# A change to a kernel

A Trainium2 kernel in raw Bass. Each change is traced through the code before it is run; then its result is given, and at the end why.

## The inputs

From the reference program:

~~~python
D_MODEL = 1024
BATCH = 1
SEQ = 512
DEPTH = 2
N_EVEN = (DEPTH + 1) // 2
N_ODD = DEPTH // 2
D_FF = 2816
POOL_WINDOWS = (2, 4, 8, 16)
POOL_GROUPS = len(POOL_WINDOWS)
POOL_DIM = D_MODEL // 2
POOL_GROUP_DIM = POOL_DIM // POOL_GROUPS
MLA_HEADS = 8
QK_NOPE_DIM = D_MODEL // 16
QK_ROPE_DIM = D_MODEL // 32
QK_HEAD_DIM = QK_NOPE_DIM + QK_ROPE_DIM
V_HEAD_DIM = D_MODEL // 16
Q_LORA_RANK = 3 * D_MODEL // 8
KV_LORA_RANK = D_MODEL // 4
ROPE_THETA = 10000.0
Q_BLOCK = 128
MIX_IN_EVEN = POOL_DIM + Q_LORA_RANK + KV_LORA_RANK + QK_ROPE_DIM
MIX_OUT_EVEN = POOL_DIM + MLA_HEADS * V_HEAD_DIM
CONV_DIM = D_MODEL
CONV_WIDTH = 3
NORM_EPS = 1e-6
DEPTH_2 = 1
MIX_WIDTH = D_MODEL
FNET_WIDTH = MIX_WIDTH // 2
FNET_GROUPS = 4
FNET_GROUP_DIM = FNET_WIDTH // FNET_GROUPS
HEAD_DIM = 64
N_Q_HEADS = (MIX_WIDTH - FNET_WIDTH) // HEAD_DIM
N_KV_HEADS = 2
GQA_GROUP = N_Q_HEADS // N_KV_HEADS
ATTN_WIDTH = N_Q_HEADS * HEAD_DIM
KV_WIDTH = N_KV_HEADS * HEAD_DIM
GRID_W = 64
def setup_inputs(seed=0):
    out = dict(first_inputs(seed))
    for name, value in second_inputs(seed + 1).items():
        if name != "x":
            out[name + "_2"] = value
    return out
def setup_inputs(seed=0):
    import zlib
    import numpy as np
    out = dict(_drawn_inputs(seed))
    spreads = {}
    factors = {'a_q_a_norm': 8.0,
     'a_kv_a_norm': 5.697,
     'a_q_head_norm': 8.0,
     'a_k_head_norm': 8.0,
     'ffn1_norm_2': 4.35,
     'mix_norm_2': 3.957,
     'fnet_b_2': 29.45,
     'q_norm_2': 8.0,
     'k_norm_2': 8.0,
     'ffn2_norm_2': 4.732}
    for name, (base, spread) in spreads.items():
        noise = np.random.default_rng([zlib.crc32(name.encode()), seed]).standard_normal(out[name].shape)
        drawn = base * np.exp(spread * noise) if base else spread * noise
        out[name] = __import__('jax').numpy.asarray(drawn.astype(out[name].dtype))
    for name, factor in factors.items():
        out[name] = (out[name] * factor).astype(out[name].dtype)
    return out
~~~

## The kernel

This version passes the check below. Parts that the changes do not touch are left out, as marked.

~~~python
from collections import namedtuple
from contextlib import ExitStack
import numpy as np
import concourse.bass as bass
from concourse import mybir
from concourse.alu_op_type import AluOpType as ALU
F = mybir.dt.float32
R = mybir.dt.float32r
ACT = mybir.ActivationFunctionType
AX = mybir.AxisListType.X
T = 512
D = 1024
KT = D // 128
EPS = 1e-6
CAP = 1024
N_RAW = 8
N_RING = 4
PLAIN = (0, 1, 2)
# ... lines 19 to 24 left out
Load = namedtuple("Load", "moves width nk slot before")
Unit = namedtuple("Unit", "width nk slot before ahead source sum")
# ... lines 27 to 39 left out
class Event:
    def __init__(self, sem):
        self.sem, self.n, self.value = sem, 0, {}
    def up(self, *names):
        self.n += 1
        self.also(*names)
        return self.sem
    def also(self, *names):
        for name in names:
            self.value[name] = self.n
class Waits:
    def __init__(self, e, counting):
        self.e, self.counting, self.seen = e, counting, {}
    def wait_ge(self, event, name):
        if name is HERE:
            value = event.n
        elif isinstance(name, int):
            value = name
        elif self.counting:
            value = event.value.get(name, 1)
        else:
            value = event.value[name]
        if value > self.seen.get(event, 0):
            self.seen[event] = value
            self.e.wait_ge(event.sem, value)
class Counting:
    def wait_ge(self, *a, **k):
        return self
    def then_inc(self, *a, **k):
        return self
    matmul = transpose = activation = tensor_tensor = scalar_tensor_tensor = tensor_scalar = wait_ge
    tensor_reduce = reciprocal = memset = dma_start = wait_ge
def bc(ap, axis, shape):
    return ap.unsqueeze(axis).to_broadcast(shape)
def rows_of(w, k0, k1, n0, n1):
    return w[k0:k1, n0:n1].rearrange("(k p) n -> p k n", p=min(128, k1 - k0))
def chunks(w, k0, k1, n0, n1, per=None):
    n = n1 - n0
    per = per or min(4, CAP // n)
    got = []
    for k in range(k0, k1, per * 128):
        top = min(k1, k + per * 128)
        full, rest = divmod(top - k, 128)
        cut = k + full * 128
        assert rest in (0, 64)
        moves = [(0, (0, n), 0, rows_of(w, k, cut, n0, n1))] if full else []
        if rest:
            moves += [(row, (0, n), full, rows_of(w, cut, top, n0, n1)) for row in (0, 64)]
        got.append((moves, n, full + (rest > 0)))
    return got
def chunks_down(w, f):
    return [c for n0, n1, per in DOWN for c in chunks(w, 0, f, 128 * n0, 128 * n1, per)]
def chunks_rest(wg, wu, parts):
    f = wg.shape[1]
    n = f - GROUPED
    return [([(0, (0, n), 0, rows_of(wg, k0, k1, GROUPED, f)), (0, (n, 2 * n), 0, rows_of(wu, k0, k1, GROUPED, f))],
             2 * n, (k1 - k0) // 128) for k0, k1 in parts]
def chunks_ffn(s, wg, wu, wd):
    got = chunks_rest(wg, wu, FIRST if s == 1 else REST)
    for n0 in range(0, GROUPED, 512):
        blocks = {}
        for kh in range(2):
            for name, w, k0 in (("B11", wg, 0), ("B12", wu, 0), ("B21", wg, 512), ("B22", wu, 512)):
                k = k0 + 256 * kh
                blocks[name, kh] = ([(0, (0, 512), 0, rows_of(w, k, k + 256, n0, n0 + 512))], 512, 2)
        got.append((s, n0 == 0, blocks))
    down = chunks_down(wd, wg.shape[1])
    down[4], down[5] = down[5], down[4]
    return got + down
LOADS = (("B11", 0), ("B12", 0), ("B11", 1), ("B12", 1), ("B22", 0), ("B22", 1), ("B21", 0), ("B21", 1))
UNITS = ("B11", "t1", "t2", "t3", "t4", "B21", "B22")
# ... lines 111 to 117 stand in the diff
    holder, ring = {}, {}
    free_at = {r: -1.0 for r in range(N_RAW)}
    sums, adds = {}, {}
    def load(chunk, allowed, last):
        r = min(allowed, key=lambda slot: (free_at[slot], slot))
        loads.append(Load(*chunk, r, holder.get(r)))
        holder[r], free_at[r] = len(loads) - 1, last
        release.append(last)
        return len(loads) - 1
    def unit(width, nk, allowed, ahead, source, total=None):
        r = min(allowed, key=lambda slot: (ring.get(slot, -1), slot))
        units.append(Unit(width, nk, r, ring.get(r), ahead, source, total))
        ring[r] = len(units) - 1
    for c in stream:
        u = len(units)
        if not isinstance(c[2], dict):
            n = load(c, PLAIN if u >= len(FIRST) else range(N_RAW), u)
            unit(c[1], c[2], PLAIN, 2, ("raw", n))
            continue
        s, first, blocks = c
        group_loads.setdefault(s, []).append(len(loads))
        if first and s in AFTER_MIXER:
            for r in range(len(PLAIN), N_RAW):
                holder[r], free_at[r] = ("end", s - 1) if s == 6 else ("out", s - 1, 7), u - 4.0
        raw = {}
        for name, kh in (sorted(LOADS, key=lambda part: UNITS.index(part[0]) if part[0] in UNITS[0:1] else LAST_USE[part[0]])
                         if first else LOADS):
            last = u + LAST_USE[name] + kh + (2 if first and name == "B12" else 0)
            raw[name, kh] = load(blocks[name, kh], range(N_RAW), last)
        for name in UNITS:
            for kh in range(2):
# ... lines 149 to 155 stand in the diff
                    adds.setdefault(s, []).append(len(units))
                elif total:
                    sums.setdefault(len(units) - (1 if first else 2), []).append(len(units))
                unit(512, 2, range(N_RING), 3, source, total)
    return loads, units, release, sums, adds, group_loads
def weight_stream(a):
    got = []
    got += chunks_ffn(1, a["ffn1_w_gate"][0], a["ffn1_w_up"][0], a["ffn1_w_down"][0])
    wi = a["a_w_in"][0]
    for n0, n1 in ((0, 256), (256, 512), (896, 1024), (1024, 1184), (512, 768), (768, 896)):
        got += chunks(wi, 0, D, n0, n1, 8 if n1 - n0 == 128 else 4)
    got += chunks(a["a_w_pool"][0].rearrange("g c d -> (g c) d"), 0, 512, 0, 128)
    for n0 in (0, 512):
        got += chunks(a["a_w_kv_up"][0], 0, 256, n0, n0 + 512)
    got += chunks(a["a_w_q_up"][0], 0, 384, 0, 288)
    got += chunks(a["a_w_out"][0], 0, 512, 0, 256)
    for n0, n1 in ((288, 576), (576, 768)):
        got += chunks(a["a_w_q_up"][0], 0, 384, n0, n1)
    for k0 in (0, 512):
        for n0 in range(256 if k0 == 0 else 0, D, 256):
            got += chunks(a["a_w_out"][0], k0, k0 + 512, n0, n0 + 256)
    for s, w, l in ((3, "ffn2", 0), (4, "ffn1", 1)):
        got += chunks_ffn(s, a[w + "_w_gate"][l], a[w + "_w_up"][l], a[w + "_w_down"][l])
    for m in range(KT):
        for part in (1, 2, 0):
            n0 = part * D + m * 128
            got += chunks(a["c_w_in"][0], 0, D, n0, n0 + 128, 8)
    got += chunks_down(a["c_w_out"][0], D)
    got += chunks_ffn(6, a["ffn2_w_gate"][1], a["ffn2_w_up"][1], a["ffn2_w_down"][1])
    got += chunks_ffn(7, a["ffn1_w_gate_2"], a["ffn1_w_up_2"], a["ffn1_w_down_2"])
    for n0, n1 in ((1024, 1280), (512, 1024), (0, 256), (256, 512)):
        got += chunks(a["w_in_2"], 0, D, n0, n1)
    got += chunks(a["dft_c"], 0, 128, 0, 256)
    got += chunks(a["dft_t"], 0, T, 0, T)
    got += chunks(a["fnet_w_2"].rearrange("g c d -> (g c) d"), 0, 512, 0, 128)
    for k0 in (0, 512):
        for n0 in range(0, D, 256):
            got += chunks(a["w_out_2"], k0, k0 + 512, n0, n0 + 256)
    got += chunks_ffn(9, a["ffn2_w_gate_2"], a["ffn2_w_up_2"], a["ffn2_w_down_2"])
    return got
def build(nc, a, out):
    ctx = ExitStack()
    with ctx:
        def sem(name):
            return ctx.enter_context(nc.semaphore(name))
        place = [nc.sbuf_base]
        def sb(name, shape, dt):
            size = 4 * int(np.prod(shape[1:]))
            at = -(-(place[0] - 128) // 256) * 256 + 128 if size >= 512 else -(-place[0] // 32) * 32
            place[0] = at + size
            return nc.alloc_sbuf_tensor_at(name, shape, dt, offset=at)
        mm, whi, act, wlo, dve, pool = (Event(sem(n)) for n in ("mm", "whi", "act", "wlo", "dve", "pool"))
# ... lines 208 to 214 stand in the diff
        Xl = sb("Xl", [128, KT, T], R)
        raw = [sb(f"raw{i}", [128, CAP], F) for i in PLAIN]
        wh = [sb(f"wh{i}", [128, CAP], R) for i in PLAIN]
        wl = [sb(f"wl{i}", [128, CAP], R) for i in PLAIN]
        par = sb("par", [128, NCOLS], F)
        spare = sb("spare", [128, 1], F)
        gain0 = sb("gain0", [128, KT], F)
        ones = sb("ones", [128, 128], F)
        identR = sb("identR", [128, 128], R)
        onesR = sb("onesR", [128, 128], R)
        maskR = sb("maskR", [128, 128], R)
        half = sb("half", [128, 32], F)
        rb_at = -(-(place[0] - 128) // 256) * 256 + 128
        rb = [sb(f"rb{i}", [128, T], F) for i in range(2)]
        sq_at = -(-(place[0] - 128) // 256) * 256 + 128
        sq = [sb(f"sq{i}", [128, T], F) for i in range(2)]
        acc_at = -(-(place[0] - 128) // 256) * 256 + 128
        acc = [sb(f"acc{i}", [128, T], F) for i in range(2)]
        diag_at = place[0]
        diag = sb("diag", [128, 2, T], R)
        r4h = sb("r4h", [128, 4], R)
        r4l = sb("r4l", [128, 4], R)
        small = [sb(f"small{i}", [128, 4], F) for i in range(2)]
        r4 = [sb(f"r4{i}", [128, 4], F) for i in range(2)]
        pairs = [ctx.enter_context(nc.psum_tensor(f"pair{i}", [128, 2, 512], F)) for i in range(4)]
        banks = [pairs[i // 2][:, i % 2, :] for i in range(8)]
        stage_base = place[0]
        def scope():
            place[0] = stage_base
        def col(name, i=0, n=1):
            c = COLS[name][0] + i
            return par[:, c:c + n]
        ident = col("ident", 0, 128)
        loads, units, release, sums_before, adds, group_loads = plan(weight_stream(a))
        stage_at = -(-(stage_base - 128) // 256) * 256 + 128
        def at(name, shape, dt, offset):
            return nc.alloc_sbuf_tensor_at(name, shape, dt, offset=stage_at + offset)
        H = at("H", [128, 22, 4, 128], F, 0)
        Hrest = at("Hrest", [128, 4, 256], F, 20 * 2048)
        Qf = [at(f"Qf{j}", [128, 4, 256], F, 16384 + 4096 * j) for j in range(3)]
        Hl = at("Hl", [128, 22, T], R, 0)
        Sf = [at(f"Sf{j}", [128, 4, 256], F, 4096 * j) for j in range(4)]
        Sh = [at(f"Sh{j}", [128, 4, 256], R, 45056 + 8192 * j) for j in range(4)]
        Sl = [at(f"Sl{j}", [128, 4, 256], R, 49152 + 8192 * j) for j in range(4)]
        part = [at(f"part{j}", [128, CAP], F, 77824 + 4096 * j) for j in range(2)]
        totals = part
        wh.append(at("wh3", [128, CAP], R, 86016))
        wl.append(at("wl3", [128, CAP], R, 90112))
        raw += [at(f"raw{i}", [128, CAP], F, 94208 + 4096 * (i - 3)) for i in range(3, N_RAW)]
        Hh0, Hh16, Hh20 = at("Hh0", [128, 16, T], R, 45056), at("Hh16", [128, 4, T], R, 77824), at("Hh20", [128, 2, T], R, 86016)
        fin = at("fin", [128, KT, T], F, 94208)
# ... lines 266 to 289 left out
        def source_of(n):
            where, i = units[n].source
            return (raw[loads[i].slot] if where == "raw" else part[i])[:, 0:units[n].nk * units[n].width]
        def part_of(n, bufs):
            return bufs[units[n].slot][:, 0:units[n].nk * units[n].width]
        def views(n):
            return [part_of(n, b).rearrange("p (k n) -> p k n", n=units[n].width) for b in (wh, wl)]
# ... lines 297 to 346 left out
        class Mixer:
            def __init__(self, s, causal, ahead, early, converts, P, tiles, stats):
                self.s, self.causal, self.ahead, self.early, self.converts = s, causal, ahead, early, converts
# ... lines 350 to 358 left out
            def early_at(self, k, when):
                t = (k - when) // 4 + self.early
                return t if (k - when) % 4 == 0 and self.early <= t < KT else None
# ... lines 362 to 414 left out
        def tensor_program(e, w):
# ... lines 416 to 418 left out
            def take(b, name):
                before, held[b] = held.get(b), name
                for event in (act, dve):
                    if ("read", before) in event.value:
                        w.wait_ge(event, ("read", before))
                return banks[b]
            def chunk():
# ... lines 426 to 430 left out
                return n, h, l, units[n].nk
# ... lines 432 to 442 left out
            def proj(outs, widths, kt, hi, lo, ready, hooks):
                into = [take(*o) for o in outs]
                k = 0
                while k < kt:
                    n, h, l, nk = chunk()
                    for kk in range(nk):
                        last = k + kk == kt - 1
                        ready(k + kk)
                        for m, wd in enumerate(widths):
                            sl = slice(sum(widths[0:m]), sum(widths[0:m + 1]))
# ... lines 453 to 467 left out
            def squares_summed(b, name, buf, source, at=0):
                bank = take(b, name)
                w.wait_ge(dve, source)
# ... lines 471 to 484 left out
            def residual(s, tile_bank, hi, lo, kt, ready):
                for t0, t1, _ in DOWN:
                    proj([(tile_bank(t), ("down", s, t)) for t in range(t0, t1)], [128] * (t1 - t0), kt, hi, lo, ready, None)
# ... lines 488 to 578 left out
            def ffn(s):
# ... lines 580 to 596 left out
                mm.also(("xused", s))
                half = last_block(s) < 128
                for t0, t1, _ in DOWN if s < 9 else DOWN[0:-1]:
                    into = [take(down_bank(s, t), ("down", s, t)) for t in range(t0, t1)]
                    order = list(FIRST_PASS if t0 == 0 else range(22))
                    while order:
                        u, h, l, nk = chunk()
                        for kk in range(nk):
                            first = len(order) == 22
# ... lines 606 to 609 left out
                            for i, bank in enumerate(into):
# ... lines 611 to 616 left out
                                else:
                                    mm3(bank[:, :], h[:, kk, sl], l[:, kk, sl], Hh(k), Hl[:, k, :], first, last, *names)
# ... lines 619 to 663 left out
            def attention(m, prepare, fill):
# ... lines 665 to 700 left out
                def turn_block(k):
                    n = m.cols(k)
                    P = m.P[k % len(m.P)]
                    event = pool if m.causal or k % 4 < 3 else act
                    w.wait_ge(event, ("weights", s, k))
                    turn(ring[0].take(("turn", s, k)), ("turn", s, k), [P[:, c * 128:(c + 1) * 128] for c in range(n // 128)])
                def start(k):
# ... lines 708 to 710 left out
                    if m.causal and 2 <= k <= m.early:
# ... lines 712 to 722 left out
                mm.also(("ahead", s))
# ... lines 724 to 755 left out
            def mixer_mla(s):
# ... lines 757 to 765 left out
                mm.also(("xused", s))
# ... lines 767 to 833 left out
            def mixer_conv(s):
# ... lines 835 to 839 left out
                mm.also(("xused", s))
# ... lines 841 to 844 left out
            def mixer_fnet(s):
# ... lines 846 to 868 left out
                mm.also(("xused", s))
# ... lines 870 to 882 left out
                mm.also(("chan", s))
# ... lines 884 to 892 left out
                w.wait_ge(pool, ("keys", s))
                for p in range(2):
                    turn(4 + p, ("kt", s, p), [gktm[:, t, p].rearrange("p a b -> p (a b)") for t in range(4)])
                over = [chunk() for _ in range(2)]
                def over_tokens(g):
                    bank = take(g, ("seq", s, g))
                    w.wait_ge(act, ("chan", s, g))
                    w.wait_ge(dve, ("chan", s, g))
                    for j in range(4):
                        n, h, l, _ = over[j // 2]
                        names = [("seq", s, g)] if j == 3 else []
                        if g == 3 and j % 2:
                            names.append(("used", n))
                        mm3(bank[:, :], gABh[:, g, j, :], gABl[:, g, j, :], h[:, j % 2, :], l[:, j % 2, :], j == 0, j == 3,
                            *names)
                over_tokens(0)
                turn_queries(6, 0)
                turn_queries(7, 1)
                over_tokens(1)
                over_tokens(2)
                ring[0] = BankRing((6, 7, 4, 5, 0, 1, 2, 3))
                def later():
                    over_tokens(3)
                    n, h, l, _ = chunk()
                    for g in range(4):
                        name = ("mixed", s, g)
                        bank = take(ring[0].take(name), name)
                        w.wait_ge(act, ("seq", s, g))
                        w.wait_ge(dve, ("seq", s, g))
                        mm3(bank[:, :], h[:, g, :], l[:, g, :], gRB[:, g, :], gRB[:, 4 + g, :], True, True, name,
                            *([("used", n)] if g == 3 else []))
                        yield
                    for g in range(4):
                        ring[0].free(("mixed", s, g))
                        yield
                    first_half(s, 0)
                    yield
                    yield
                    yield
                    ring[0].free(("half", s, 0))
                attention(mB, prepare, later())
            for s in range(1, 10):
                {2: mixer_mla, 5: mixer_conv, 8: mixer_fnet}.get(s, ffn)(s)
                mm.also(("end", s))
            assert used[0] == len(units), (used, len(units))
        def scalar_program(e, w):
            act.n = whi.n = 0
            split, used, squares = [0], [0], [0]
            def high():
                n = split[0]
                if n == len(units):
# ... lines 944 to 950 stand in the diff
                    i = units[n].source[1]
                    w.wait_ge(raw_in[loads[i].slot], ("w", i))
                if units[n].before is not None:
                    w.wait_ge(mm, ("used", units[n].before))
                e.activation(part_of(n, wh), source_of(n), ACT.Copy).then_inc(whi.up(("w", n)), 1)
            def use(chunks=1):
                for _ in range(chunks):
                    used[0] += 1
                    while split[0] < len(units) and split[0] - units[split[0]].ahead < used[0]:
                        high()
            def square(src, dst=None, scale=1.0, view=lambda b: b[:, :]):
                if dst is None:
                    c = squares[0]
                    squares[0] += 1
                    if c >= 2:
                        w.wait_ge(dve, ("summed", c - 2))
                    e.activation(view(sq[c % 2]), src, ACT.Square, scale=scale).then_inc(act.up(("square", c)), 1)
                else:
                    e.activation(dst, src, ACT.Square).then_inc(act.up(), 1)
            def x_square(s, t):
                if t == 0 and s >= 2:
                    w.wait_ge(mm, ("stat", s - 1))
                square(X[:, t, :], acc[s % 2][:, :] if t == 0 else None)
            def x_high(s, t, gain, *free):
                w.wait_ge(dve, ("x", s, t))
                w.wait_ge(par_in, 16)
                w.wait_ge(mm, free)
                e.activation(Xh[:, t, :], X[:, t, :], ACT.Copy, scale=col(gain, t)).then_inc(act.up(("xh", s, t)), 1)
            def copy(dst, src, *names, scale=1.0):
                e.activation(dst, src, ACT.Copy, scale=scale).then_inc(act.up(*names), 1)
            def factors(s, b=7):
                w.wait_ge(mm, ("rb", s))
                copy(rb[s % 2][:, :], banks[b][:, :], ("rb", s), ("read", ("rb", s)))
            def begin_ffn(s):
                if s in (3, 9):
                    w.wait_ge(mm, ("out", s - 1, 7))
                else:
                    begin(s)
            def begin(s):
                for event in (mm, act, dve, pool):
                    if s > 1:
                        w.wait_ge(event, ("end", s - 1))
            def residual(s, kt, gain):
                for t0, t1, per in DOWN if s < 9 else DOWN[0:-1]:
                    if t0 > 0 or s == 5:
                        use(-(-kt // per))
                    for t in range(t0, t1):
                        if gain:
                            x_high(s, t, gain, "xused", s)
                        w.wait_ge(dve, ("x", s, t))
                        x_square(s, t)
# ... lines 1002 to 1020 left out
            def ffn(s):
# ... lines 1022 to 1032 left out
                for k in range(4):
                    copy(Qf[0][:, k, :], X[:, k, 0:256], ("first half", s), scale=gain_of(s, k))
# ... lines 1035 to 1141 left out
            def mixer_mla(s):
# ... lines 1143 to 1151 left out
                def latent(n):
# ... lines 1153 to 1157 left out
                    act.also(("zsq", s, n))
# ... lines 1159 to 1296 left out
                                 bias=col("fb", g)).then_inc(act.up(("ch", s, g)), 1)
                def later():
                    for _ in range(3):
                        yield
                    weighed(3)
                    use()
                    mixed(0)
                    mixed(1)
                    yield
                    mixed(2)
                    mixed(3)
                    for _ in range(7):
                        yield
                attention(mB, prepare, later())
                mixer_out(s, "ffn2_2")
            w.wait_ge(pool, "ones")
            copy(spare[:, :], ones[:, 0:1])
            w.wait_ge(gain_in, 16)
            for t in range(KT):
                w.wait_ge(x_in[t], 16)
                copy(Xh[:, t, :], X[:, t, :], ("xh", 0, t), scale=gain0[:, t:t + 1])
                for k in {2: (0, 1, 2), 7: (3, 4)}.get(t, ()):
                    x_square(0, k)
                if t in (0, 1, 2, 4, 6):
                    high()
            def constants():
                w.wait_ge(par_in, 16)
                copy(identR[:, :], ident)
                w.wait_ge(pool, "ones")
                copy(onesR[:, :], ones[:, :], "ones")
                copy(maskR[:, :], col("mask", 0, 128), "mask")
            for s in range(1, 10):
                {2: mixer_mla, 5: mixer_conv, 8: mixer_fnet}.get(s, ffn)(s)
                act.also(("end", s))
            use(3)
            for part, (q0, q1) in enumerate(HALVES):
                w.wait_ge(dve, ("x", 9, 7, part))
                e.activation(fsq[:, q0:q1], X[:, 7, q0:q1], ACT.Square).then_inc(act.up(("fsq", part)), 1)
                if part == 0:
                    for t in range(2):
                        copy(fin[:, t, 256:512], X[:, t, 256:512], ("scaled", t), scale=col("final", t))
            w.wait_ge(mm, ("row", 10))
            copy(rb[0][:, 0:256], banks[LAST[0][1]][:, 0:256], ("row", 10))
        def vector_program(e, w):
            dve.n = wlo.n = 0
            split, used, sums = [0], [0], [0]
            def half_of(source):
                where, i = source
                return (raw[loads[i].slot] if where == "raw" else part[i])[:, :]
            def add(n):
                a, b, op = units[n].sum
                for where, i in (a, b):
                    if where == "raw":
                        w.wait_ge(raw_in[loads[i].slot], ("w", i))
                w.wait_ge(dve, HERE)
                e.tensor_tensor(half_of(units[n].source), half_of(a), half_of(b), op).then_inc(dve.up(("t", n)), 1)
            def low():
                n = split[0]
                if n == len(units):
                    return
                for m in sums_before.get(n, ()):
                    add(m)
                split[0] += 1
                w.wait_ge(whi, ("w", n))
                if units[n].before is not None:
                    w.wait_ge(mm, ("used", units[n].before))
                e.tensor_tensor(part_of(n, wl), source_of(n), part_of(n, wh).bitcast(F), ALU.subtract).then_inc(
                    wlo.up(("w", n)), 1)
            def use(chunks=1):
                for _ in range(chunks):
                    used[0] += 1
                    while split[0] < len(units) and split[0] - units[split[0]].ahead < used[0]:
                        low()
            def tt(dst, a, b, op, *names):
                e.tensor_tensor(dst, a, b, op).then_inc(dve.up(*names), 1)
            def stt(dst, a, scalar, b, op0, op1, *names):
                e.scalar_tensor_tensor(dst, a, scalar, b, op0, op1).then_inc(dve.up(*names), 1)
            def ts(dst, a, s1, s2, op0, op1, *names):
                if op1 is None:
                    e.tensor_scalar(dst, a, s1, s2, op0).then_inc(dve.up(*names), 1)
                else:
                    e.tensor_scalar(dst, a, s1, s2, op0, op1).then_inc(dve.up(*names), 1)
            def add_square(dst, *names):
                c = sums[0]
                sums[0] += 1
                w.wait_ge(act, ("square", c))
                w.wait_ge(dve, HERE)
                tt(dst[:, :], dst[:, :], sq[c % 2][:, :], ALU.add, ("summed", c), *names)
            def reduce_square(dst, n, c0):
                c = sums[0]
                sums[0] += 1
                w.wait_ge(act, ("square", c))
                e.tensor_reduce(dst, sq[c % 2][:, 0:n].rearrange("p (h c) -> p h c", c=c0), AX, ALU.add).then_inc(
                    dve.up(("summed", c)), 1)
            def x_low(s, t, gain, *free):
                w.wait_ge(act, ("xh", s, t))
                w.wait_ge(dve, ("x", s, t))
                w.wait_ge(mm, free)
                stt(Xl[:, t, :], X[:, t, :], col(gain, t), Xh[:, t, :].bitcast(F), ALU.mult, ALU.subtract, ("xl", s, t))
            def x_square(s, t):
                if t > 0:
                    add_square(acc[s % 2], ("sq", s))
            def add_to_x(s, t, bank, product, name):
                w.wait_ge(mm, product)
                tt(X[:, t, :], bank[:, :], X[:, t, :], ALU.add, name, ("read", product))
            def variance(dst, b, n, product, *names):
                w.wait_ge(mm, product)
                ts(dst[:, :], banks[b][:, 0:4], 1.0 / n, EPS, ALU.mult, ALU.add, ("read", product), *names)
# ... lines 1405 to 1420 left out
            def begin(s):
                for event in (mm, act, dve, pool):
                    if s > 1:
                        w.wait_ge(event, ("end", s - 1))
            def residual(s, tile_bank, kt, factor, gain):
                for t0, t1, per in DOWN if s < 9 else DOWN[0:-1]:
                    if t0 > 0 or s == 5:
                        use(-(-kt // per))
                    for t in range(t0, t1):
                        w.wait_ge(mm, ("down", s, t))
                        stt(X[:, t, :], banks[tile_bank(t)][:, :], factor, X[:, t, :], ALU.mult, ALU.add, ("x", s, t),
# ... lines 1432 to 1452 left out
            def gate(s, g, first):
                for i in range(2):
                    t = first + i
                    h = H[:, 4 * g:4 * g + 4, t, :]
                    a = (U1 if first == 0 else U3)[:, i, :].rearrange("p (k f) -> p k f", k=4)
                    w.wait_ge(act, ("silu", s, g, t))
                    w.wait_ge(dve, (("C12" if first == 0 else "C22"), s, g))
                    stt(h, h, r4[s % 2][:, t:t + 1], a, ALU.mult, ALU.mult, *([("h", s, g), ("gated", s, g + 1)] if first == 0 else []))
# ... lines 1461 to 1471 left out
            def hidden(g, first):
                return H[:, 4 * g:4 * g + 4, first:first + 2, :].rearrange("p k t f -> p t k f")
            def blocks(ap):
                return ap[:, :, :].rearrange("p t (k f) -> p t k f", k=4)
            def ffn(s):
# ... lines 1477 to 1486 left out
                w.wait_ge(act, ("first half", s))
# ... lines 1488 to 1499 left out
                for g in range(5):
                    for u in range(14):
# ... lines 1502 to 1507 left out
                        if u == 8:
                            w.wait_ge(mm, ("D", s, g))
                            w.wait_ge(dve, ("U2", s, g))
                            tt(U3[:, :, :], d[:, :, :], U2[:, :, :], ALU.add, ("U3", s, g), ("read", ("D", s, g)))
# ... lines 1512 to 1516 left out
                        if u == 10:
                            w.wait_ge(mm, ("B2", s, g))
                            tt(U3[:, :, :], b[:, :, :], U3[:, :, :], ALU.add, ("C21", s, g), ("read", ("B2", s, g)))
# ... lines 1520 to 1558 left out
            def attention(m, prepare, fill, scales):
# ... lines 1560 to 1576 left out
                def put(h):
# ... lines 1578 to 1582 left out
                    tt(low, bank[64:128, :], low.bitcast(F), ALU.add, ("cl", s, g), ("read", ("out", s, h)))
                def half_add(t):
                    add_to_x(s, t, banks[bank_of["half", s, t]], ("half", s, t), ("x1", s, t))
                def start(k):
# ... lines 1587 to 1591 left out
                    if m.causal and 2 <= k <= m.early:
# ... lines 1593 to 1633 left out
            def mixer_mla(s):
# ... lines 1635 to 1653 left out
                def pooling():
                    for g in range(4):
                        u, ends = ups[g], [aT1, aT2]
                        src = u
                        for k in range(g + 1):
# ... lines 1659 to 1662 left out
                            tt(dst[:, 16:528], src[:, 16:528], src[:, 16 - o:528 - o], ALU.add)
# ... lines 1664 to 1716 left out
                e.tensor_reduce(assr[:, :], akrs[:, :, :], AX, ALU.add).then_inc(dve.up(), 1)
# ... lines 1718 to 1741 left out
                for c in range(2):
# ... lines 1743 to 1751 left out
                    tt(avk[:, :, hs], assk[:, :, hs], bc(assr[:, :], 2, [128, 4, 4]), ALU.add)
                    w.wait_ge(dve, HERE)
                    ts(avk[:, :, hs], avk[:, :, hs], 1.0 / 96, EPS, ALU.mult, ALU.add, ("vk", s, c))
# ... lines 1755 to 1762 left out
                def queries(g):
                    h0, nh = QGROUPS[g]
                    hs = slice(h0, h0 + nh)
                    for t in range(4):
# ... lines 1767 to 1772 left out
                        if t == 3:
# ... lines 1774 to 1776 left out
                            ts(avq[:, :, hs], avq[:, :, hs], 1.0 / 96, EPS, ALU.mult, ALU.add, ("vq", s, g))
# ... lines 1778 to 1811 left out
            def mixer_conv(s):
                begin(s)
                r = rb[s % 2][:, :]
                for m in range(KT):
# ... lines 1816 to 1835 left out
                    stt(y[:, :], u[:, 1:T + 1], c1, y[:, :], ALU.mult, ALU.add)
                    w.wait_ge(dve, HERE)
                    stt(y[:, :], u[:, 2:T + 2], c2, y[:, :], ALU.mult, ALU.add)
# ... lines 1839 to 1846 left out
            def mixer_fnet(s):
# ... lines 1848 to 1870 left out
                for blk in range(2):
# ... lines 1872 to 1891 left out
                    if blk == 0:
                        w.wait_ge(dve, HERE)
                        ts(gvk[:, :, :], gssk[:, :, :], 1.0 / 64, EPS, ALU.mult, ALU.add, ("vk", s))
# ... lines 1895 to 1900 left out
                ts(gvq[:, :, :], gvq[:, :, :], 1.0 / 64, EPS, ALU.mult, ALU.add, ("vq", s))
# ... lines 1902 to 1906 left out
                def fold(g):
# ... lines 1908 to 1916 left out
                    tt(half[:, 0:256], Z[:, 0:256], Z[:, 512:256:-1], ALU.add)
# ... lines 1918 to 1965 left out
                def mixed_low(g):
                    w.wait_ge(act, ("ch", s, g))
                    stt(Xl[:, g, :], banks[bank_of["mixed", s, g]][:, :], col("fb", g), Xh[:, g, :].bitcast(F), ALU.add,
# ... lines 1969 to 1974 left out
                    mixed_low(0)
                    mixed_low(1)
                    yield
                    mixed_low(2)
                    yield
                    mixed_low(3)
                    for _ in range(4):
                        yield
                    add_to_x(s, 0, banks[bank_of["half", s, 0]], ("half", s, 0), ("x1", s, 0))
                    for _ in range(3):
                        yield
                attention(mB, prepare, later(), None)
                mixer_out(s, "ffn2_2")
            w.wait_ge(gain_in, 16)
            for t in range(KT):
                w.wait_ge(x_in[t], 16)
                w.wait_ge(act, ("xh", 0, t))
                stt(Xl[:, t, :], X[:, t, :], gain0[:, t:t + 1], Xh[:, t, :].bitcast(F), ALU.mult, ALU.subtract,
                    ("xl", 0, t))
                for k in {2: (1, 2), 7: (3, 4)}.get(t, ()):
                    x_square(0, k)
                if t in (0, 1, 2, 4, 6):
                    low()
            for s in range(1, 10):
                {2: mixer_mla, 5: mixer_conv, 8: mixer_fnet}.get(s, ffn)(s)
                dve.also(("end", s))
            def last_add(part):
                q = slice(*HALVES[part])
                w.wait_ge(mm, ("down", 9, 7, part))
                stt(X[:, 7, q], banks[LAST[part][0]][:, q], 0.5, X[:, 7, q], ALU.mult, ALU.add, ("x", 9, 7, part))
            def last_norm(part):
                w.wait_ge(mm, ("stat", 10, part))
                ts(small[part][:, 0:2], banks[LAST[part][1]][:, 0:2], 1.0 / D, EPS, ALU.mult, ALU.add, ("var", 10, part))
                w.wait_ge(pool, ("r4", 10, part))
                tt(fdiag[part][:, :].rearrange("p (t q) -> p t q", t=2), bc(ident, 1, [128, 2, 128]),
                   bc(r4[part][:, 0:2], 2, [128, 2, 128]), ALU.mult, ("diag", 10, part))
            def last_scale(part, tiles):
                q = slice(*HALVES[part])
                w.wait_ge(mm, ("rb", 10, part))
                for t in tiles:
                    stt(fin[:, t, q], X[:, t, q], col("final", t), banks[LAST[part][2]][:, 0:256], ALU.mult, ALU.mult,
                        ("fin", t, part))
            use(3)
            last_add(0)
            last_norm(0)
            w.wait_ge(dve, ("x", 9, 7, 0))
            last_scale(0, (0, 1, 2, 3, 4, 5))
            last_add(1)
            last_scale(0, (6, 7))
            last_norm(1)
# ... lines 2025 to 2031 stand in the diff
            def begin(s):
                for event in (mm, act, dve, pool):
                    w.wait_ge(event, ("end", s - 1))
            def inverse_root(dst, src, shape, name, source):
                n = int(np.prod(shape))
                h = half[:, 0:n]
                if len(shape) == 2:
                    h = h.rearrange("p (a b) -> p a b", a=shape[0])
                w.wait_ge(dve, source)
                w.wait_ge(pool, "half")
                tt(dst, src, h, ALU.pow, name)
            def add_weights(n):
                (_, block), (where, onto), _ = units[n].sum
                w.wait_ge(raw_in[loads[block].slot], ("w", block))
                if where == "raw":
                    w.wait_ge(raw_in[loads[onto].slot], ("w", onto))
                    target = raw[loads[onto].slot]
                else:
                    w.wait_ge(whi, ("w", n - 4))
# ... lines 2051 to 2061 stand in the diff
                for n in adds[s][early:]:
                    add_weights(n)
            def norm(s):
                inverse_root(r4[s % 2][:, :], small[s % 2][:, :], [4], ("r4", s), ("var", s))
            def attention(m, fill):
                s = m.s
                def normalise(k):
                    if not m.causal and k % 4 == 3:
                        return
                    n, P = m.cols(k), m.P[k % len(m.P)]
                    w.wait_ge(act, ("exp", s, k))
                    w.wait_ge(dve, ("inv", s, k))
                    e.tensor_scalar(P[:, 0:n], P[:, 0:n], m.Li[:, k:k + 1], None, ALU.mult).then_inc(
                        pool.up(("weights", s, k)), 1)
                for k in range(33):
                    next(fill, None)
                    next(fill, None)
                    if k > 0:
                        normalise(k - 1)
            def mixer_mla(s):
                begin(s)
                for b in (*ups, aT1, aT2):
                    e.memset(b[:, 0:16], 0.0).then_inc(pool.up(("zeros", s)), 1)
                norm(s)
                inverse_root(ar4[1][:, :], asmall[1][:, :], [4], ("r4", s, "kv"), ("var", s, "kv"))
                turns = [0]
                def rotate(dst, n, *names):
                    c = turns[0]
                    turns[0] += 1
                    w.wait_ge(dve, ("rotate", s, c))
                    tt(dst, ara[c % 2][:, 0:n, :], arb[c % 2][:, 0:n, :], ALU.add, ("rotated", s, c), *names)
                rotate(akrr[:, :, :], 4, ("krr", s))
                def finish_keys(c, t):
                    hs = slice(4 * c, 4 * c + 4)
                    w.wait_ge(pool, ("rk", s, c))
                    tt(aktm[:, t, hs, 64:96], bc(akrr[:, t, :], 1, [128, 4, 32]), bc(ark[:, t, hs], 2, [128, 4, 32]),
                       ALU.mult, ("keys", s, c, t))
                for c in range(2):
                    hs = slice(4 * c, 4 * c + 4)
                    inverse_root(ark[:, :, hs], avk[:, :, hs], [4, 4], ("rk", s, c), ("vk", s, c))
                    if c == 0:
                        inverse_root(ar4[0][:, :], asmall[0][:, :], [4], ("r4", s, "q"), ("var", s, "q"))
                    else:
                        for t in range(4):
                            finish_keys(0, t)
                def queries(g):
                    h0, nh = QGROUPS[g]
                    hs = slice(h0, h0 + nh)
                    for t in range(4):
                        yield
                        w.wait_ge(act, ("pooled", s, 3))
# ... lines 2113 to 2130 left out
            def mixer_fnet(s):
# ... lines 2132 to 2136 left out
                def rotate(dst, n, *names):
# ... lines 2138 to 2143 left out
                    tt(dst, A, B, ALU.add, ("rotated", s, c), *names)
# ... lines 2145 to 2163 left out
            for s in range(1, 10):
                {2: mixer_mla, 5: mixer_conv, 8: mixer_fnet}.get(s, ffn)(s)
                pool.also(("end", s))
# ... lines 2167 to 2172 left out
        def sync_program(e, w):
            for event in (*raw_in, *x_in, *turned_in, par_in, gain_in, out_in):
                event.n = 0
            def fetch(n):
                moves, width, nk, r, before = loads[n]
# ... lines 2178 to 2180 left out
                elif before:
                    for event in (mm, act, dve, pool) if before[0] == "end" else (mm,):
                        w.wait_ge(event, before)
                for row, (c0, c1), k0, src in moves:
                    dst = raw[r][row:row + src.shape[0], 0:nk * width].rearrange("p (k n) -> p k n", n=width)
                    e.dma_start(dst[:, k0:k0 + src.shape[1], c0:c1], src).then_inc(raw_in[r].sem, 16)
                    raw_in[r].n += 16
                raw_in[r].also(("w", n))
            def moves(s, m):
                w.wait_ge(dve, ("squares", s, m))
                for dst, src in block_moves(s, m):
                    e.dma_start(dst, src).then_inc(turned_in[m].sem, 16)
                    turned_in[m].n += 16
                    turned_in[m].also(("turned", s, m))
# ... lines 2195 to 2204 left out
            def load_x(t):
                e.dma_start(X[:, t, :], a["xT"][t * 128:(t + 1) * 128, :]).then_inc(x_in[t].sem, 16)
            e.dma_start(gain0[:, :], a["par"][:, 0:KT]).then_inc(gain_in.sem, 16)
# ... lines 2208 to 2221 left out
            e.dma_start(par[:, :], a["par"]).then_inc(par_in.sem, 16)
            for n in range(13, len(loads)):
# ... lines 2224 to 2227 left out
            for part, (q0, q1) in enumerate(HALVES):
                for t in ((0, 2, 4, 6), (2, 0, 4, 6))[part]:
                    w.wait_ge(pool if t == 0 and part == 1 else dve, ("fin", t + 1, part))
                    e.dma_start(out[t * 128:(t + 2) * 128, q0:q1].rearrange("(k p) n -> p k n", p=128),
                                fin[:, t:t + 2, q0:q1]).then_inc(out_in.sem, 16)
# ... lines 2233 to 2235 left out
        block = ctx.enter_context(nc.Block())
        @block.sync
        def _(e):
            sync_program(e, Waits(e, False))
        @block.tensor
        def _(e):
            tensor_program(e, Waits(e, False))
        @block.scalar
        def _(e):
            scalar_program(e, Waits(e, False))
        @block.vector
        def _(e):
            vector_program(e, Waits(e, False))
        @block.gpsimd
        def _(e):
            gpsimd_program(e, Waits(e, False))
def shape_constants():
# ... lines 2253 to 2267 left out
    out["mask"] = np.where(np.arange(128)[None, :] > np.arange(128)[:, None], -1e30, 0.0)
# ... lines 2269 to 2321 left out
~~~

## The check

Each version is built for the chip and then run in the instruction-level simulator with its race detector on. The run must end, and the outputs must be finite and agree with the reference within bounds. A version can fail by a data race, a semaphore race, a deadlock, NaN or inf, wrong values, a read of memory that it has not written, or a refusal by the build. The simulator fills memory that was never written with NaN and refuses most reads of bytes that still belong to an earlier tile.

## Change 1, to the kernel above

~~~diff
--- before.py
+++ after.py
@@ -111,7 +111,6 @@
 LAST_USE = {"B12": 2, "B11": 6, "B21": 10, "B22": 12}
 AFTER_MIXER = (3, 6, 9)
 SUMMED_LATE = (1, 3, 9)
-ADDED_FIRST = (1, 3, 9)
 def plan(stream):
     loads, units, release = [], [], []
     group_loads = {}
@@ -149,7 +148,7 @@
                 b11, b12, b21, b22 = (("raw", raw[b, kh]) for b in ("B11", "B12", "B21", "B22"))
                 part = ("part", kh)
                 source, total = {
-                    "t1": (b12, (b11, b12, None) if first and s in ADDED_FIRST else (b12, b11, ALU.add)), "t2": (part, (b22, b12, ALU.add)),
+                    "t1": (b12, (b11, b12, None)), "t2": (part, (b22, b12, ALU.add)),
                     "t3": (b11, (part, b11, ALU.subtract)), "t4": (part, (b21, part, None)),
                     "B11": (b11, None), "B22": (b22, None), "B21": (b21, None)}[name]
                 if total and total[2] is None:
@@ -208,7 +207,7 @@
         raw_in = [Event(sem(f"raw_in{i}")) for i in range(N_RAW)]
         par_in, gain_in, out_in = Event(sem("par_in")), Event(sem("gain_in")), Event(sem("out_in"))
         x_in = [Event(sem(f"x_in{t}")) for t in range(KT)]
-        added = [Event(sem(f"added{i}")) for i in range(2)]
+        added = {where: [Event(sem(f"added_{where}{i}")) for i in range(2)] for where in ("raw", "part")}
         turned_in = [Event(sem(f"turned_in{m}")) for m in range(6)]
         X = sb("X", [128, KT, T], F)
         Xh = sb("Xh", [128, KT, T], R)
@@ -944,7 +943,7 @@
                     return
                 split[0] += 1
                 if units[n].sum and units[n].sum[2] is None:
-                    w.wait_ge(added[n % 2], ("t", n))
+                    w.wait_ge(added[units[n].sum[1][0]][n % 2], ("t", n))
                 elif units[n].sum:
                     w.wait_ge(dve, ("t", n))
                 else:
@@ -2025,7 +2024,7 @@
             last_scale(1, range(2, KT))
         def gpsimd_program(e, w):
             pool.n = 0
-            for event in added:
+            for event in added["raw"] + added["part"]:
                 event.n = 0
             def tt(dst, a, b, op, *names):
                 e.tensor_tensor(dst, a, b, op).then_inc(pool.up(*names), 1)
@@ -2051,11 +2050,11 @@
                     w.wait_ge(wlo, ("w", n - 4))
                     w.wait_ge(dve, ("t", n - 2))
                     target = totals[onto]
-                e.dma_start(target[:, :], raw[loads[block].slot][:, :], accum_op=ALU.add).then_inc(added[n % 2].sem, 16)
-                added[n % 2].n += 16
-                added[n % 2].also(("t", n))
+                e.dma_start(target[:, :], raw[loads[block].slot][:, :], accum_op=ALU.add).then_inc(added[where][n % 2].sem, 16)
+                added[where][n % 2].n += 16
+                added[where][n % 2].also(("t", n))
             def ffn(s):
-                early = 2 if s in ADDED_FIRST else 0
+                early = 2
                 for n in adds[s][0:early]:
                     add_weights(n)
                 norm(s)
~~~

### Trace

**Step 1. The diff, hunk by hunk.**
- Constants: `ADDED_FIRST` is deleted.
- `plan`: `t1` is always `(b12, (b11, b12, None))`, so it lands in `adds[s]` and no longer in `sums`, for every group of every FFN.
- `added`: a dict of two lists, "raw" and "part", with two semaphores each. This makes two semaphores more.
- `high()`: waits on `added[units[n].sum[1][0]][n % 2]`.
- `gpsimd_program`: resets all four events.
- `add_weights`: increments by 16 the event chosen by `where`.
- gpsimd `ffn`: `early = 2` for every s.

**Step 2. Names.** `ADDED_FIRST` occurred in the constant, in `plan` and in gpsimd `ffn`. All three printed uses are gone. Lines left out cannot be checked for others. For t1, `sum[1]` is `b12 = ("raw", load)`, so `sum[1][0]` is "raw". For t4, `sum[1]` is `("part", kh)`, so it is "part". `add_weights` unpacks the same field as `where`, so waiter and incrementer agree on the key.

**Step 3. Does `early = 2` pick the right units?** Within a group starting at unit B the indices are B11 = B, B+1; t1 = B+2, B+3; t2 = B+4, B+5; t3 = B+6, B+7; t4 = B+8, B+9; B21 = B+10, B+11; B22 = B+12, B+13. For each s, `adds[s]` is now B+2, B+3, B+8, B+9 and then the same for the next group. Its first two entries are the first group's t1 pair, which wait only on `raw_in`. For s = 4, 6 and 7 these now precede `norm(s)`. They need blocks that the sync queue loads. No printed line makes those loads wait on `("r4", s)`, so no cycle shows; lines 2178 to 2180 are left out.

**Step 4. Can two DMAs in flight share one semaphore?** The DMA page of the Trainium skill warns that two in-flight DMAs on one semaphore let a wait pass early.
- Raw list: t1 of the next group follows t4 of this group on the Pool queue. That t4 waits for `("t", n - 2)`, this group's t3, on DVE. The t3 sum comes after `low(B+2)` or `low(B+3)`, which waits whi, which waited on `added`. So the older t1 has landed.
- Part list: t4 of the next group waits for whi of its t2. ACT issues that after it waited for the older t4.

Parity n % 2 separates kh 0 from kh 1, and B moves by 14, so each kh keeps its parity inside an FFN. No semaphore race is found.

**Step 5. Who reads b12 after t1, in the first group of an FFN?** t2 is `(part, (b22, b12, ALU.add))`, and its b12 must already hold b11 + b12. Its sum is keyed `len(units) - (1 if first else 2)`. With `first`, t2 kh0 (B+4) is added at the start of `low(B+3)`. By then `low(B+2)` has waited `whi ("w", B+2)`. ACT raised that after `w.wait_ge(added["raw"][...], ("t", B+2))`. For kh1, the sum B+5 is added in `low(B+4)`, after `low(B+3)`. Both are ordered, so the first groups hold for all s, including s = 4, 6 and 7.

**Step 6. The same in a later group.** Here the key is `len(units) - 2`. t2 kh0 (B+4) is added at the start of `low(B+2)`. The body of `low` runs `for m in sums_before.get(n, ()): add(m)` before `w.wait_ge(whi, ("w", n))`. When `add(B+4)` runs, the newest whi wait is B+1, from `low(B+1)`. B+1 is B11 kh1, whose `high` takes the else branch and waits on `raw_in`, not on `added`. ACT's wait on `added["raw"]` for B+2 comes after that increment, so nothing has passed it on to DVE.

Does `add` wait for the accumulate itself? Its waits are `raw_in[...]` for a and b, then `w.wait_ge(dve, HERE)`. `raw_in` covers only the load that brought b12 in. `HERE` covers only DVE's own work. Neither mentions `added`.

Under the old lines the t1 sum of a later group was a DVE `add`, keyed B+2 − 2 = B, and `dve, HERE` ordered it before `add(B+4)`. That wait went away with the move to the DMA queue and nothing took its place.

**Step 7. Can another wait cover it?** `low(B+1)` waits `mm ("used", before)`, and `before` is the holder of the ring slot four units back, so it concerns earlier units. PE cannot have used B+2 yet. The Pool issues t1 of this group after t4 of the previous one, gated only by `raw_in` of b11 and b12. DVE does not wait for this t1 before `add(B+4)`. The DVE lines in the group loop are partly left out. They would help if, before `add(B+4)`, DVE waited there on `added` for this t1 or, for example, on something ACT raises after its wait in `high(B+2)`, and no printed line does so.

Concretely, in s = 1, second group: the GpSimd DMA reads raw[b12], adds raw[b11] and writes it back, while DVE's `add(B+4)` reads the same [128, 1024] of raw[b12]. The skill's DMA page says that the data has landed only once the full semaphore increment has arrived, and DVE does not wait for it.

**Step 8. The kh1 sum and t3.** t2 kh1 (B+5) is added in `low(B+3)`, after whi of B+2 only. Its b12 kh1 is accumulated by t1 kh1 = B+3, so it races in the same way. t3 kh0 (B+6) is keyed B+4 and overwrites b11, which the DMA reads. It follows `low(B+2)` and is covered. t3 kh1 in `low(B+5)` follows `low(B+3)` and is covered too. The fault is therefore confined to t2's read of b12.

**Step 9. Operands.** `accum_op=ALU.add` is issued from gpsimd, which the skill names as the only queue allowed to accumulate. Both sides are fp32 in SBUF and name each element once, so this is legal.

**Step 10. Weighing.** Every FFN has four later groups, each with two unordered read/write pairs on raw[b12]. The missing edge is in the program on any schedule, so a race detector should report it in the first FFN's second group. Wrong sums in t2 and t4 would only be a possible consequence, depending on timing. No deadlock or build refusal was found. The forecast is a data race between the Pool's accumulating DMA into b12 and DVE's t2 sum.

Verdict before the run: it fails with a data race (chance of passing: 5 in 100).

### Result

The version failed with a data race.

~~~text
RaceCondition: Single-core race (core 0)
READ(raw0_52) without proper synchronization with prior op WRITE(raw0_52) that updates added_raw1 to 32, but this READ only waited on added_raw1 >= 16. The prior op is SDMA packets on SWDGE queue 0 (qPoolDynamic) engines 0,1,2,3,4,5,6,7,8,9,10,11,12,13,14,15 (#4 on engine 0).
Prior Instruction I-24605 :  PL DMACopy wait:S[raw_in0]>=64 out=[dt.float32@raw0_52_set:[[1024, 128], [1, 1024]]] in=[dt.float32@raw7_108_set:[[1024, 128], [1, 1024]]] queue=qPoolDynamic mode=Copy oob_is_err=True cce_op=AluOpType.add single_packet=False ant_dge_precooked=False  update:S[added_raw1]+=16
Current Instruction I-19594 : DVE TensorTensor wait:S[dve]>=38 out=[dt.float32@part0_100_set:[[1024, 128], [1, 1024]]] in=[dt.float32@raw1_53_set:[[1024, 128], [1, 1024]], dt.float32@raw0_52_set:[[1024, 128], [1, 1024]]] op=AluOpType.add  update:S[dve]++1
~~~

## Trying a fix

Step 6 found this fault: DVE's t2 sum (b22 in raw1, b12 in raw0, into part0) has waited only for added_raw1 >= 16, while Pool's t1 accumulate into raw0 takes it to 32. A repair must make `add` wait for t1, unit n - 2, for both kh.

~~~diff
--- before.py
+++ after.py
@@ -1345,4 +1345,6 @@
             def add(n):
                 a, b, op = units[n].sum
+                if op == ALU.add:
+                    w.wait_ge(added["raw"][n % 2], ("t", n - 2))
                 for where, i in (a, b):
                     if where == "raw":
~~~

With t1 gone from DVE, only t2 uses `ALU.add` there, and unit n - 2 is its t1 with the same kh and parity. The wait needs the full increment of that DMA. The t1 loads come before the b22 load that `add` already awaits, and Pool's earlier t4 needs only finished sums, so no cycle shows. The next increment follows the counted one. The first two adds ahead of `norm` in s = 4, 6 and 7 remain the main untested risk. Chance of passing: 84 in 100.

The patched version passed the check.

The run confirms that t2's read of b12 is now ordered in every group; the patched version was not run on a chip. It cures the fault and keeps the whole change; `low` would await the same DMA through `whi` anyway, and in first groups the wait is redundant. "Must make `add` wait" is too strong: a later key, with b12 released later, would also order it. "Needs only finished sums" is false: t4 also waits `raw_in`, `whi` and `wlo`.

## Why change 1 failed

The deciding rule is in the DMA page of the Trainium skill: only the full completion count shows that a DMA's data has landed. Before the change, a later group's `t1` was itself a DVE `add`, so `w.wait_ge(dve, HERE)` ordered it before `t2`. First groups are protected by their later key. A chip could read stale b12, so harm is possible there too; not run.

The trace in hindsight. Step 6 decided it, with step 7 for the missing cover and step 10 for the second group; their findings hold. In step 6, "That wait went away" must be read as the ordering: `w.wait_ge(dve, HERE)` still stands in `add`, but `t1` is no longer DVE work that it covers. Step 10 names wrong sums in t2 and t4 only; t3 is `(part, b11, ALU.subtract)` and would take in the wrong t2 as well. The result settles step 7's doubt over left-out DVE lines, since no hidden wait covered the read. The kh 1 pair of step 8 is faulty by the same lines, though the message names kh 0 alone. In the patched version the condition `op == ALU.add` holds for kh 1 as well, so that pair is ordered too. Step 2 rested on unseen lines for other uses of `ADDED_FIRST`, and step 3 on left-out lines of `fetch`; the passing run reports no fault from either, nor from the two early adds for s = 4, 6 and 7.

To carry over. When a sum moves from an engine's own queue to an accumulating DMA, list every later reader of its result and every later writer of either operand that the old same-engine wait ordered. For each, check that a wait on the DMA's full semaphore count, direct or through another engine, comes before that access in the issue order of the engine that makes it.
